# A change to a kernel

A Trainium2 kernel in raw Bass. Each change is traced through the code before it is run; then its result is given, and at the end why.

## The inputs

From the reference program:

~~~python
D_MODEL = 1024
BATCH = 1
SEQ = 256
DEPTH = 2
CHUNK = 64
Q_BLOCK = 128
N_A_LAYERS = DEPTH // 2
N_B_LAYERS = DEPTH - N_A_LAYERS
SSM_GROUP = 16
SSM_GROUPS = D_MODEL // SSM_GROUP
SSM_STATE = 64
DT_MIN = 0.001
DT_MAX = 0.1
N_HEADS = 16
QK_NOPE_DIM = 64
QK_ROPE_DIM = 32
V_HEAD_DIM = 64
Q_LORA_RANK = 256
KV_LORA_RANK = 256
ROPE_THETA = 10000.0
ATTN_SCALE = 1.0 / math.sqrt(QK_NOPE_DIM + QK_ROPE_DIM)
D_FF = ((8 * D_MODEL + 3 * 256 - 1) // (3 * 256)) * 256
EPS = 1e-6
DEPTH_2 = 1
N_META = 16
BLOCK_Q = 128
META_PAD = BLOCK_Q - N_META
ATTN_HEADS = 8
HEAD_DIM = 64
ATTN_WIDTH = ATTN_HEADS * HEAD_DIM
CONV_GROUPS = 8
CONV_WIDTH = 512
CONV_K = 3
D_FF_2 = 2816
NORM_EPS = 1e-6
IN_SPLITS = (ATTN_WIDTH, ATTN_WIDTH, ATTN_WIDTH, ATTN_HEADS,
             CONV_WIDTH, CONV_WIDTH, CONV_WIDTH, D_MODEL, D_MODEL)
IN_COLS = ATTN_WIDTH * 3 + ATTN_HEADS + CONV_WIDTH * 3 + D_MODEL * 2
_drawn_inputs = setup_inputs
def setup_inputs(seed=0):
    out = dict(first_inputs(seed))
    for name, value in second_inputs(seed + 1).items():
        if name != "x":
            out[name + "_2"] = value
    return out
def setup_inputs(seed=0):
    import zlib
    import numpy as np
    out = dict(_drawn_inputs(seed))
    spreads = {}
    factors = {'norm1_g': 8.0,
     'norm2_g': 4.294,
     's5_lam_re': 200.0,
     's5_log_dt': 2.708,
     's5_b_re': 3.537,
     's5_b_im': 3.44,
     's5_c_re': 3.438,
     's5_c_im': 3.49,
     's5_b_glu': 8.0,
     'kv_ada_b': 6.524,
     'kv_norm_g': 8.0,
     'kv_a_norm_g': 8.0,
     'k_nope_norm_g': 8.0,
     'k_rope_norm_g': 8.0,
     'mla_q_norm_g': 8.0,
     'mla_q_nope_norm_g': 8.0,
     'mla_q_rope_norm_g': 8.0,
     'b_forget_2': 95.088,
     'g_ffn2_post_2': 16.714,
     'meta_tokens_2': 6.545,
     'g_ffn1_pre_2': 8.0,
     'g_ffn1_post_2': 8.0,
     'g_mix_pre_2': 4.634,
     'g_mix_post_2': 7.512,
     'g_ffn2_pre_2': 3.071}
    for name, (base, spread) in spreads.items():
        noise = np.random.default_rng([zlib.crc32(name.encode()), seed]).standard_normal(out[name].shape)
        drawn = base * np.exp(spread * noise) if base else spread * noise
        out[name] = __import__('jax').numpy.asarray(drawn.astype(out[name].dtype))
    for name, factor in factors.items():
        out[name] = (out[name] * factor).astype(out[name].dtype)
    return out
~~~

## The kernel

This version passes the check below. Parts that the changes do not touch are left out, as marked.

~~~python
import math
import numpy as np
import concourse.bass as bass
from concourse import mybir
from contextlib import ExitStack
D = 1024
SEQ = 256
NMETA = 16
TALL = SEQ + NMETA
F = 2816
P = 128
KT = D // P
FT = F // P
# ... lines 14 to 21 left out
NCH = SEQ // CHUNK
SCALE1 = 1.0 / math.sqrt(QK1)
SCALE2 = DH2 ** -0.5
QT2 = ((0, 144), (144, 272))
CONV_FROM = NMETA - 2
TCONV = TALL - CONV_FROM
NEG = -1e30
MAGIC = 1.5 * 2.0 ** 23
MAGIC14 = 1.5 * 2.0 ** 9
TWO_PI = 2.0 * math.pi
C1 = 6.28125
C2 = float(np.float32(np.round((TWO_PI - C1) * 2 ** 22) / 2 ** 22))
C3 = TWO_PI - C1 - C2
PI_IN = 3.1415925
SLOTS = 4
SLOTF = KT * 288
# ... lines 38 to 45 stand in the diff
def constants():
    c = np.zeros((P, C_END), np.float32)
    c[:, C_ID:C_ID + P] = np.eye(P)
    c[:, C_ONE1024:C_ONE1024 + P] = 1.0 / D
    c[:, C_ONE256:C_ONE256 + P] = 1.0 / 256
    c[0:NOPE, C_BLK:C_BLK + NOPE] = 1.0 / NOPE
    c[NOPE:QK1, C_BLK + NOPE:C_BLK + QK1] = 1.0 / ROPE
    for j in range(ROPE // 2):
        c[NOPE + ROPE // 2 + j, C_ROT + NOPE + j] = -1.0
        c[NOPE + j, C_ROT + NOPE + ROPE // 2 + j] = 1.0
    r = np.arange(P)
    for q, (at, keys) in enumerate(QT2):
        c[:, C_TRI + at:C_TRI + at + keys] = np.where(np.arange(keys)[None, :] <= (NMETA + q * P + r)[:, None], 0.0, NEG)
    half = (r[:, None] < 64) & (r[None, :] >= 64)
    c[:, C_MASK:C_MASK + P] = np.where(half, NEG, 0.0)
    c[:, C_MASK + 2 * P:C_MASK + 3 * P] = np.where(half, NEG, 0.0)
# ... lines 62 to 80 left out
def build(nc, A, out):
# ... lines 82 to 85 left out
    with ctx:
# ... lines 87 to 98 left out
        STD = sb("STD", [P, 512])
# ... lines 100 to 114 left out
        PS = ctx.enter_context(nc.psum_tensor("PS", [P, 8, 512], fp32))
# ... lines 116 to 125 left out
        WH, at = arena(0, SLOTS, KT * 256, area=PARTS)
        S5_AT = at
        SDH, _ = arena(0, HEADS1, 2 * SEQ)
        HL, at = arena(at, KT, TALL, area=PARTS)
# ... lines 130 to 132 left out
        BRAW, at = arena(S5_AT, 2, PAIRS, GCH)
        BTMP, at = arena(at, 2, PAIRS, GCH)
        CTF, at = arena(LAYER_AT, CHUNK * 2, KT * P)
        KW_AT = at
        KWF, at = arena(KW_AT, CHUNK, KT * P)
        BDK, at = arena(KW_AT, 2, 2 * PAIRS * 32)
        CSET, _ = arena(KW_AT + 2 * KT * P, 4, PAIRS, GCH)
        CIM, _ = arena(LAYER_AT + 6 * KT * P, 2, PAIRS, GCH)
        COS, at = arena(at, 4, KT, NCH)
        SIN, at = arena(at, 4, KT, NCH)
        RMUL, at = arena(at, PAIRS, NCH)
        CTMP, _ = arena(at - 3 * 4 * KT * NCH, 4, PAIRS, GCH)
        WORK, at = arena(at, 4, 512)
        BPOW, _ = arena(at - 4 * 512, 4, PAIRS, GCH)
        LAM, at = arena(at, 8, PAIRS)
        POW, at = arena(at, 2 * CHUNK, PAIRS)
        WPOW, at = arena(at, 2 * CHUNK, PAIRS)
        PTMP, at = arena(at, 4, 64)
        R4, at = arena(at, 2, PAIRS)
# ... lines 152 to 157 stand in the diff
        WORK0, _ = arena(S5_AT, 4, 512)
        CT4, BT4 = ([[t[:, 2 * k + i, :].rearrange("p (k c) -> p k c", c=P) for i in range(2)] for k in range(CHUNK)]
                    for t in (CTF, BTF))
        KW4 = [KWF[:, d, :].rearrange("p (k c) -> p k c", c=P) for d in range(CHUNK)]
        WORK2, _ = arena(2 * KT * 256, 8, 512)
        PC2, PS2 = ([v.rearrange("p (a q j) -> p q a j", a=2, j=NCH) for v in
                     [t[:, 2 * b + i, :] for t, n in ((WORK0, 2), (WORK, 2), (WORK2, 4)) for b in range(n)]] for i in range(2))
        XIN = SQ[:, :, :].rearrange("p a b -> p (a b)")[:, 0:2 * D].rearrange("p (a b) -> p a b", b=D)
        QH, at = arena(LAYER_AT, HEADS1, SEQ)
        KH, at = arena(at, HEADS1, SEQ)
        VT, at = arena(at, 2, HEADS1 * VDIM)
        HK, at = arena(at, KT, SEQ)
        OAH, _ = arena(at - KT * SEQ, KT, SEQ, area=PARTS)
        OAL, at = arena(at, KT, SEQ, area=PARTS)
        CKV, at = arena(at, 2, SEQ)
        QA, at = arena(at, 2, SEQ)
        KR, at = arena(at, 3, SEQ)
        COSQ, at = arena(at, SEQ)
        SINQ, at = arena(at, SEQ)
        SQH, at = arena(at, 2, 2 * SEQ)
        ROT, at = arena(at, 2 * SEQ)
        SM1, at = arena(at, 3, 3 * P)
        PT1, at = arena(at, 2, 3 * P)
        POSF, at = arena(at, 2, SEQ)
        assert at <= ROWS_AT
        POSI, at = arena(at, SEQ)
        assert at <= ROWS_AT
        POSI = POSI.bitcast(i32)
        YB, at = arena(LAYER_AT, KT, TALL)
        MIX_AT = at
        HIDH, at = arena(at, FT, TALL, area=PARTS)
        HIDL, at = arena(at, FT, TALL, area=PARTS)
# ... lines 190 to 197 left out
        at = MIX_AT
        Q2, at = arena(at, 4, SEQ)
        K2, at = arena(at, 4, TALL)
        V2, at = arena(at, 3, HEADS2 * DH2)
        CB, at = arena(at, 4, SEQ)
        CC, at = arena(at, 4, TCONV)
        CU, at = arena(at, 4, TCONV)
        GAT, at = arena(at, 2 * KT, SEQ)
        FROW, at = arena(at, 6, TALL)
        FQ, at = arena(at, 2, HEADS2)
        FB, at = arena(at, HEADS2, 416)
        SM2, at = arena(at, 3, 416)
        PT2, at = arena(at, 2, 640)
        CBH, at = arena(at, 4, SEQ, area=PARTS)
        CBL, at = arena(at, 4, SEQ, area=PARTS)
# ... lines 213 to 230 left out
        AT = {}
        def stream(label, view, kts, c0, c1, width):
            AT[label] = len(UNITS)
            for c in range(c0, c1, width):
                UNITS.append((view[:, kts[0]:kts[1], c:min(c + width, c1)], kts[1] - kts[0], min(width, c1 - c)))
        def stream_ffn(label, gate, g0, up, u0, down):
            AT[label] = len(UNITS)
            UNITS.extend([("ffn", label, None)] * (FT + 16))
            SPLIT.extend(range(AT[label], len(UNITS)))
            FFN[label] = (gate, g0, up, u0, down)
        FFN = {}
        SPLIT = []
        ADA0, ADA1, ADA_KV = w_view("ada_w", 0), w_view("ada_w", 1), w_view("kv_ada_w")
        stream("ada_front", ADA0, (0, KT), 0, ADA_FRONT * 512, 256)
        stream("glu", w_view("s5_w_glu", 0), (0, KT), 0, D, 256)
# ... lines 246 to 252 stand in the diff
        stream("wo", w_view("mla_w_o", 0), (0, KT), 0, D, 256)
        stream_ffn("ffn1", w_view("ffn_w_gate", 1), 0, w_view("ffn_w_up", 1), 0, w_view("ffn_w_down", 1))
        w1 = w_view("w_ffn1_in_2", 0)
        stream_ffn("ffn2", w1, 0, w1, F // 256, w_view("w_ffn1_out_2", 0))
        wi = w_view("w_in_2", 0)
        stream("q2", wi, (0, KT), 0, 512, 256)
        stream("k2", wi, (0, KT), 512, 1024, 256)
        stream("v2", wi, (0, KT), 1024, 1536, 256)
        stream("f2", wi, (0, KT), 1536, 1544, 8)
        stream("cin", wi, (0, KT), 1544, 3080, 256)
        stream("gates", wi, (0, KT), 3080, 5128, 256)
        stream("conv_br", w_view("w_conv_branch_2", 0), (0, 4), 0, D, 512)
        stream("attn_br", w_view("w_attn_branch_2", 0), (0, 4), 0, D, 512)
        stream("w_out", w_view("w_out_2", 0), (0, KT), 0, D, 256)
        w2 = w_view("w_ffn2_in_2", 0)
# ... lines 268 to 285 left out
        names = """unit_done rope_used const_loaded x_loaded meta_loaded vrow_zero vrow_loaded c_loaded s5_loaded b_loaded cm_loaded pos_loaded bf_loaded
            tr_ready tr_used lam_ready lam_used bt_ready bt_used ct_ready ct_used bd_zero cact_ready late_loaded cexp_ready lrow_dve lrow_act
            lam_pow b_pow c_pow ct_exp bd_exp k_ready k_used r_ready turn_low s_done gelu_read ada_sum
            scan_ready z_ready meta_used row_copied ada_cols turn_sin turn_cos xt_ready res_ready norm_sq norm_stat norm_std norm_scaled h_ready
# ... lines 290 to 298 left out
        S = {n: sem(n) for n in names}
# ... lines 300 to 307 left out
        MT = FT // 2
# ... lines 309 to 314 left out
        ADA_LAST = ADA_FRONT + len(ADA_FFN0)
        def ada_unit(s):
            if s < ADA_FRONT:
                return 2 * s
            n = 2 * (s - ADA_LAST)
            return AT["ada_gap"] + n if n < 4 else AT["ada_late"] + n - 4
# ... lines 321 to 330 left out
        def _(sp):
# ... lines 332 to 339 left out
            while u < len(UNITS):
                if u == 2:
                    sp.dma_start(CN[:, C_LATE:], A["consts"][:, C_LATE:]).then_inc(S["late_loaded"], 16)
                if u == SLOTS:
# ... lines 344 to 351 left out
                    for at, parts in ((VAT["q96"], ("mla_q_nope_norm_g", "mla_q_rope_norm_g")),
                                      (VAT["k96"], ("k_nope_norm_g", "k_rope_norm_g"))):
                        for name, c0, n in zip(parts, (0, NOPE), (NOPE, ROPE)):
                            src = A[name] if len(A[name].shape) == 2 else A[name].unsqueeze(0)
                            sp.dma_start(VROW[at % P:at % P + 1, 1, c0:c0 + n], src).then_inc(S["vrow_loaded"], 16)
# ... lines 357 to 366 left out
                if kts == "ffn0":
                    for j in range(MT):
                        pair(j, j, None)
                else:
                    with sp.Fori(0, MT // 2) as i:
                        for q in range(2):
                            pair(i * 2 + q, q, i)
                    pair(MT - 1, MT - 1, None)
                u += 2 * MT
# ... lines 376 to 386 left out
        def _(pool):
# ... lines 388 to 398 left out
            for n in range(2 * len(ADA_FFN0)):
                s, h = ADA_FFN0[n // 2], n % 2
                w, at = (ADA0, s) if s < 12 else (ADA1, s - 12) if s < 24 else (ADA_KV, s - 24)
                if n >= 3:
                    pool.wait_ge(S["ada_sum"], n - 2)
# ... lines 404 to 410 left out
        def _(act):
# ... lines 412 to 425 left out
            def std(n):
# ... lines 427 to 430 left out
                link(nc.scalar.activation(STD[:, 0:T], PS[:, STAT_BANK[n], 0:T], ACT.Ln, bias=eps))
                nc.scalar.activation(RSTD[:, 0:T], STD[:, 0:T], ACT.Exp, scale=-0.5).then_inc(S["norm_std"], 1)
# ... lines 433 to 467 left out
            def silu_ffn(f):
                T, u0, base = FFN_TOK[f], AT[FFNS[f]], MT * f
                def pair(j, p, q, i=None):
# ... lines 471 to 475 left out
                    else:
                        act.wait_ge(S["gate_scaled"], j + (base - MT + 1))
# ... lines 478 to 487 left out
                if f == 0:
                    for j in range(MT):
                        pair(j, j % 2, j)
                    for d in range(4, 16):
                        w_high(u0 + 2 * MT + d)
# ... lines 493 to 498 left out
                for j in range(8, MT):
                    pair(j, j % 2, j)
                for d in range(4, 16):
                    w_high(u0 + 2 * MT + d)
# ... lines 503 to 533 left out
            def row_copy(s):
                act.wait_ge(S["unit_done"], ada_unit(s) + 2)
                if s >= 2:
                    act.wait_ge(S["ada_cols"], s - 1)
                nc.scalar.copy(ROWS[:, s % 2, :], PS[:, 4 if s < ADA_FRONT else 7, :]).then_inc(S["row_copied"], 1)
# ... lines 539 to 655 left out
            nc.scalar.activation(STD[:, :], PS[:, 5, :], ACT.Ln, bias=eps)
            link(nc.scalar.activation(SDH[0:QK1, 0, 0:SEQ], PS[0:QK1, 6, 0:SEQ], ACT.Ln, bias=eps[0:QK1]))
            nc.scalar.activation(STD[:, :], STD[:, :], ACT.Exp, scale=-0.5).then_inc(S["kv_std"], 1)
            nc.scalar.activation(SDH[0:QK1, 0, 0:SEQ], SDH[0:QK1, 0, 0:SEQ], ACT.Exp, scale=-0.5).then_inc(S["kv_std"], 1)
            row_copy(ADA_LAST)
            row_copy(ADA_LAST + 1)
# ... lines 662 to 682 left out
                    if s1 % 4 == 3:
                        sd = SDH[0:rows, s1 - 3:s1 + 1, :]
                        act.wait_ge(S["hp_ln"], s1 + 1)
                        nc.scalar.activation(sd, sd, ACT.Exp, scale=-0.5).then_inc(S["hp_std"], 1)
            for h in range(HEADS1 + 3):
                if h < HEADS1:
                    act.wait_ge(S["smax_ready"], h + 1)
                    q, k = SM1[:, h % 3, 0:P], SM1[:, h % 3, P:3 * P]
                    b = 4 * (h % 3)
                    nc.scalar.activation(q, q, ACT.Exp, bias=SMALL[:, b:b + 1], accum_out=SMALL[:, b + 2:b + 3])
                    nc.scalar.activation(k, k, ACT.Exp, bias=SMALL[:, b + 1:b + 2], accum_out=SMALL[:, b + 3:b + 4])\
                        .then_inc(S["exp_ready"], 1)
                if 2 <= h <= HEADS1 + 1:
                    g = h - 2
                    act.wait_ge(S["pt_ready"], g + 1)
# ... lines 698 to 704 stand in the diff
                    act.wait_ge(S["o_ready"], g + 1)
                    nc.scalar.copy(OAH[:, g // 2, :], PS[:, 4 + g // 2 % 2, 0:SEQ]).then_inc(S["o_hi"], 1)
                    if g >= 9:
                        w_highs("wo", (g - 9) // 2)
            act.wait_ge(S["ada_used"], 2)
            nc.scalar.copy(HH[:, :, SEQ:SEQ + 2], MOD[:, 48 + ADA_SHIFT2:56 + ADA_SHIFT2].unsqueeze(2).broadcast_to([P, KT, 2]))\
                .then_inc(S["shift_hi"], 1)
            for c in range(4):
                gained(3, GS[:, 3, :], 2 * c, 2 * c + 2)
                if c != 2:
                    w_highs("ffn1", c - c // 3)
                squared(3, 2 * c, 2 * c + 2)
            w_highs("ffn1", 3)
            std(3)
            silu_ffn(1)
# ... lines 720 to 791 left out
            link(nc.scalar.activation(STD[:, 0:2], PS[:, STAT_BANK[9]:STAT_BANK[9] + 2, SEQ], ACT.Ln, bias=eps))
            nc.scalar.activation(RSTD[:, 0:2], STD[:, 0:2], ACT.Exp, scale=-0.5).then_inc(S["row_std"], 1)
        @block.vector
        def _(dve):
# ... lines 796 to 825 left out
                x, T = x_of(n), N_TOK[n]
                for m in range(m0, m1):
                    dve.wait_ge(S["norm_hi"], KT * IN_PARTS[n] + m + 1)
                    V.scalar_tensor_tensor(HL[:, m, 0:T], x[:, m, :], gains[:, m:m + 1], HH[:, m, 0:T].bitcast(fp32), MUL, SUB)\
                        .then_inc(S["h_ready"], 1)
            def gains(name):
                return VEC[:, VAT[name]:VAT[name] + KT]
            def w_low(u, i=None, at=None):
                n = SPLIT_AT[u] + 1
                dve.wait_ge(S["w_hi"], n if i is None else i * 4 + n)
                w = width(u if at is None else at)
                V.tensor_tensor(WL[:, u % SLOTS, 0:w], RING[:, u % SLOTS, 0:w], WH[:, u % SLOTS, 0:w].bitcast(fp32), SUB)\
                    .then_inc(S["w_lo"], 1)
            def w_lows(label, *which):
                for n in which:
# ... lines 841 to 850 stand in the diff
                    if k == 0:
                        ins = V.tensor_scalar(acc, ADW[:, n % 3, k % 4, :], CACT[:, k:k + 1], None, MUL)
                    else:
                        ins = V.scalar_tensor_tensor(acc, ADW[:, n % 3, k % 4, :], CACT[:, k:k + 1], acc, MUL, ADD)
                    if k % 4 < 3:
                        link(ins)
                ins.then_inc(S["ada_sum"], 1)
            def ffn(f):
                T, u0, base = FFN_TOK[f], AT[FFNS[f]], MT * f
# ... lines 860 to 866 stand in the diff
                        up = SQ[:, 2 * p:2 * p + 2, 0:T]
                        dve.wait_ge(S["unit_done"], j * 2 + (u0 + 1))
                        if f == 1:
                            V.tensor_copy(GB[:, p, 0:2], PS[:, 4 * p:4 * p + 2, T])
                        V.tensor_tensor(SG[:, p, :, 0:T], PS[:, 4 * p:4 * p + 2, 0:T], by_token, MUL).then_inc(S["gate_scaled"], 1)
                        dve.wait_ge(S["unit_done"], j * 2 + (u0 + 2))
                        if f == 1:
                            V.tensor_copy(GB[:, p, 2:4], PS[:, 4 * p + 2:4 * p + 4, T])
                        V.tensor_tensor(up, PS[:, 4 * p + 2:4 * p + 4, 0:T], by_token, MUL).then_inc(S["up_read"], 1)
                        dve.wait_ge(S["silu_ready"], j + (base + 1))
                        dve.wait_ge(S["up_read"], j + (base - MT + 1))
                        if f == 1:
                            for t in range(2):
                                ins = V.scalar_tensor_tensor(SG[:, p, t, 0:T], up[:, t, :], GB[:, p, 2 + t:3 + t], SG[:, p, t, 0:T], ADD, MUL)
                        else:
# ... lines 882 to 888 left out
                if f == 0:
                    for j in range(MT):
                        pair(j, j % 2, j)
                    return
                rstd(FFN_NORM[f])
                pair(0, 0, 0)
                pair(1, 1, 1)
                with dve.Fori(1, 4) as i:
                    pair(i * 2, 0, 0, i)
                    pair(i * 2 + 1, 1, 1, i)
                for j in range(8, MT):
                    pair(j, j % 2, j)
            def down_used(f, gate_col=None, following=None):
                u0 = AT[FFNS[f]] + 2 * MT
                for m in range(KT):
                    if m % 2 == 0:
                        c = m // 2
                        if c < 3:
# ... lines 907 to 915 stand in the diff
                        dve.wait_ge(S["unit_done"], u0 + 4 * c + 4)
                    T = FFN_TOK[f]
                    y = PS[:, 4 + m % 4, 0:T]
                    if gate_col is None:
                        V.tensor_copy(YB[:, m, 0:T], y).then_inc(S["res_ready"], 1)
                        if f == 3:
                            V.tensor_scalar(H[:, m, 0:T], y, GH[:, 2, m:m + 1], None, MUL).then_inc(S["yg_ready"], 1)
                    else:
                        V.scalar_tensor_tensor(X[:, m, NMETA:], y, MOD[:, gate_col + m:gate_col + m + 1],
                                               X[:, m, NMETA:], MUL, ADD).then_inc(S["res_ready"], 1)
                    if f == 1 and m % 2:
                        rest(4, gains("g_ffn1_pre_2"), m - 1, m + 1)
                    if m % 2 and m < KT - 1:
                        w_low(u0 + 4 * (m // 2) + 7)
            posts = [0]
# ... lines 931 to 980 left out
            def modulation(c0, c1, raw=None):
                link(V.tensor_tensor(MOD[:, c0:c1], PS[:, 7, c0:c1] if raw is None else raw, VEC[:, c0:c1], ADD))
# ... lines 983 to 1043 left out
            dve.wait_ge(S["ada_cols"], 4)
            modulation(0, 16)
# ... lines 1046 to 1129 left out
            w_lows("glu", 2, 3)
            dve.wait_ge(S["ada_cols"], ADA_FRONT)
            modulation(16, 4 * ADA_FRONT)
            gain(1, ADA_SCALE2, VAT["norm2_g"])
            for k, (name, c) in enumerate((("g_ffn1_post_2", 0.5), ("g_mix_post_2", 1.0), ("g_ffn2_post_2", 0.5))):
                ins = V.tensor_scalar(GH[:, k, :], VEC[:, VAT[name]:VAT[name] + KT], c, None, MUL)
            link(ins)
            for m in range(KT):
                dve.wait_ge(S["sig_ready"], m + 1)
                v = SG[:, m // 2 % 2, m % 2, 0:SEQ]
                link(V.tensor_tensor(v, v, SQ[:, m, 0:SEQ], MUL))
                V.scalar_tensor_tensor(X[:, m, NMETA:], v, MOD[:, ADA_GATE1 + m:ADA_GATE1 + m + 1], X[:, m, NMETA:], MUL, ADD)\
                    .then_inc(S["res_ready"], 1)
                if m in (1, 3):
                    w_lows("ffn0", m // 2)
            low(1, GS[:, 1, :], ADA_SHIFT2)
            w_lows("ffn0", 2, 3)
            ffn(0)
            dve.wait_ge(S["ada_cols"], ADA_FRONT + 5)
# ... lines 1149 to 1155 stand in the diff
            rstd(2)
            scaled(2, GS[:, 4, :], HK, "hk_scaled")
            scaled(2, GS[:, 2, :], H, "norm_scaled")
            R = slice(NOPE, QK1)
            dve.wait_ge(S["pos_loaded"], 16)
            link(V.tensor_copy(POSF[R, 0, :], POSI[R, :]))
            link(V.tensor_scalar(POSF[R, 0, :], POSF[R, 0, :], CN[R, C_INV:C_INV + 1], None, MUL))
            link(V.tensor_scalar(POSF[R, 1, :], POSF[R, 0, :], 1.0 / TWO_PI, MAGIC, MUL, ADD))
            link(V.tensor_scalar(POSF[R, 1, :], POSF[R, 1, :], MAGIC, None, SUB))
            for c in (C1, C2, C3):
                link(V.scalar_tensor_tensor(POSF[R, 0, :], POSF[R, 1, :], -c, POSF[R, 0, :], MUL, ADD))
            link(V.tensor_scalar(POSF[R, 0, :], POSF[R, 0, :], PI_IN, -PI_IN, ALU.min, ALU.max))
            V.scalar_tensor_tensor(POSF[R, 1, :], POSF[R, 0, :], -1.0, POSF[R, 0, :], MUL, ALU.max).then_inc(S["rope_ang"], 1)
            dve.wait_ge(S["kv_std"], 2)
            for i in range(2):
                V.scalar_tensor_tensor(CKV[:, i, :], PS[:, i, 0:SEQ], vec("kv_a_norm_g", i), STD[:, 0:SEQ], MUL, MUL)
                V.scalar_tensor_tensor(QA[:, i, :], PS[:, 3 + i, 0:SEQ], vec("mla_q_norm_g", i), STD[:, SEQ:], MUL, MUL)
# ... lines 1173 to 1179 left out
            dve.wait_ge(S["ada_cols"], ADA_LAST + 2)
            modulation(64, 72, PS[:, 6, 384:392])
# ... lines 1182 to 1226 left out
                    ins.then_inc(S["s_sb"], 1)
                    dve.wait_ge(S["s_sb"], h + 1)
                    V.reduce_max(SMALL[:, b:b + 1], v[:, 0:P], AX.X, negate=True)
                    V.reduce_max(SMALL[:, b + 1:b + 2], v[:, P:], AX.X, negate=True).then_inc(S["smax_ready"], 1)
                if h >= 1:
                    g = h - 1
                    v, b = SM1[:, g % 3, :], 4 * (g % 3)
                    dve.wait_ge(S["exp_ready"], g + 1)
                    link(V.reciprocal(SMALL[:, b + 2:b + 4], SMALL[:, b + 2:b + 4]))
                    V.tensor_scalar(v[:, 0:P], v[:, 0:P], SMALL[:, b + 2:b + 3], None, MUL)
                    V.tensor_scalar(v[:, P:], v[:, P:], SMALL[:, b + 3:b + 4], None, MUL).then_inc(S["prob_ready"], 1)
                if h % 2 == 0 and h // 2 + 2 < HEADS1 // 2:
                    rope(h // 2 + 2)
                if h >= 6 and h % 2 == 0:
                    heads_low((h - 6) // 2)
# ... lines 1242 to 1250 stand in the diff
            V.tensor_tensor(HL[:, :, SEQ:SEQ + 2], MOD[:, 48 + ADA_SHIFT2:56 + ADA_SHIFT2].unsqueeze(2).broadcast_to([P, KT, 2]),
                            HH[:, :, SEQ:SEQ + 2].bitcast(fp32), SUB)
            for m in range(KT):
                if m % 2 == 0:
                    dve.wait_ge(S["unit_done"], AT["wo"] + m // 2 + 1)
                V.scalar_tensor_tensor(X[:, m, NMETA:], PS[:, (6 + m) % 8, 0:SEQ], MOD[:, 48 + ADA_GATE1 + m:49 + ADA_GATE1 + m],
                                       X[:, m, NMETA:], MUL, ADD).then_inc(S["res_ready"], 1)
                if m % 2:
                    rest(3, GS[:, 3, :], m - 1, m + 1)
                if m in (1, 3):
                    w_lows("ffn1", m // 2)
            w_lows("ffn1", 2, 3)
            ffn(1)
            down_used(1, 48 + ADA_GATE2, "ffn2")
            w_lows("ffn2", 1, 2, 3)
# ... lines 1266 to 1273 left out
            r_conv = STD[:, CONV_FROM:TALL].unsqueeze(1).broadcast_to([P, 2, TCONV])
            V.tensor_tensor(STD[:, 0:TALL], RSTD[:, :], RSTD[:, :], MUL).then_inc(S["dve_step"], 1)
# ... lines 1276 to 1417 left out
        def _(pe):
            def mm(o, lhsT, rhs, start, stop):
                return nc.tensor.matmul(o, lhsT, rhs, start=start, stop=stop)
# ... lines 1421 to 1423 left out
            def stat(n):
                T = N_TOK[n]
                for m in range(KT):
                    pe.wait_ge(S["norm_sq"], KT * n + m + 1)
                    ins = mm(PS[:, STAT_BANK[n], 0:T], ones1024, SQ[:, m, 0:T], m == 0, m == KT - 1)
                ins.then_inc(S["norm_stat"], 1)
            def linear(u, banks, src, T, first=None, k0=0):
# ... lines 1431 to 1433 left out
                for t, b in enumerate(banks):
                    for k in range(kts):
                        if first is not None and t == 0:
                            pe.wait_ge(S[first[0]], first[1] + k + 1)
                        ins = mm(PS[:, b, 0:T], w[:, k, t * P:(t + 1) * P], src[:, k, 0:T], k == 0, k == kts - 1)
                ins.then_inc(S["unit_done"], 1)
            def keep_busy(n, src, bank=7):
                for k in range(n):
                    mm(PS[:, bank, 0:SEQ], src[:, k % 4, 0:P], src[:, k % 4, 0:SEQ], True, True)
# ... lines 1443 to 1445 left out
            def mm3(o, w, x, start, stop):
                (wh, wl), (xh, xl) = w, x
                mm(o, wl, xh, start, False)
                mm(o, wh, xh, False, False)
                return mm(o, wh, xl, False, stop)
# ... lines 1451 to 1461 left out
            def ada_rows(s):
                if s >= 1:
                    pe.wait_ge(S["row_copied"], s if s < ADA_FRONT else s - len(ADA_FFN0))
                for h in range(2):
# ... lines 1466 to 1468 left out
                    b, c0 = 4 if s < ADA_FRONT else 7, h * 256
                    for k in range(KT):
                        g = slice(32 * (k % 4), 32 * (k % 4) + 32)
                        ins = mm(PS[g, b, c0:c0 + 256], CACT[:, k:k + 1].broadcast_to([P, 32]), w[:, k, :], k < 4, k >= 4)
                    ins.then_inc(S["unit_done"], 1)
            def ada_cols(s):
                if s < ADA_FRONT:
                    b, at = 7, 4 * s
                elif s < ADA_LAST:
                    b, at = 2, SEQ + 4 * (s - ADA_FRONT)
                elif s < ADA_LAST + 2:
                    b, at = 6, 384 + 4 * (s - ADA_LAST)
                else:
                    b, at = 2, 384 + 4 * (s - ADA_LAST - 2)
                from_sums = ADA_FRONT <= s < ADA_LAST
                if from_sums:
                    pe.wait_ge(S["ada_sum"], 2 * (s - ADA_FRONT) + 2)
                else:
# ... lines 1487 to 1495 stand in the diff
                w = [parts(v, KT, 256) for v in (u, u + 1)]
                for k in range(KT):
                    pe.wait_ge(S["h_ready"], first + k + 1)
                    for side in sides:
                        for t in range(2):
                            ins = mm3(PS[:, 2 * side + t, 0:T], [v[:, k, t * P:(t + 1) * P] for v in w[side]],
                                      [v[:, k, 0:T] for v in src], k == 0, k == KT - 1)
                        if k == KT - 1:
                            ins.then_inc(S["unit_done"], 1)
            def ffn(f):
                T, u0, hb = FFN_TOK[f], AT[FFNS[f]], MT * f
                TM = T + 2 if f == 1 else T
                def gate_up(j, q, p, i=None, first=None):
                    if not (isinstance(j, int) and j < 2):
                        if f == 0:
                            pe.wait_ge(S["hid_ready"], j + (hb - 1))
                        else:
                            pe.wait_ge(S["up_read"], j + (hb - MT - 1))
                    for side in range(2):
# ... lines 1515 to 1521 stand in the diff
                        for t in range(2):
                            for k in range(KT):
                                if first is not None and side == 0 and t == 0:
                                    pe.wait_ge(S["h_ready"], first + k + 1)
                                ins = mm3(PS[:, 4 * p + 2 * side + t, 0:TM], [v[:, k, t * P:(t + 1) * P] for v in w],
                                          [v[:, k, 0:TM] for v in (HH, HL)], k == 0, k == KT - 1)
                        ins.then_inc(S["unit_done"], 1)
                if f == 0:
                    gate_up(0, 0, 0, first=KT * FFN_H[f])
                else:
                    if f == 1:
                        pe.wait_ge(S["res_ready"], KT * R_WO + 6)
                    if f == 3:
                        outer(u0, (HH, HL), TM, KT * FFN_H[f], (0, 1))
                    else:
# ... lines 1537 to 1540 left out
                if f == 0:
                    for j in range(2, MT):
                        gate_up(j, j, j % 2)
                else:
                    with pe.Fori(1, MT // 2) as i:
                        gate_up(i * 2, 0, 0, i)
                        gate_up(i * 2 + 1, 1, 1, i)
                    gate_up(MT - 1, MT - 1, 0)
                u0 += 2 * MT
                pe.wait_ge(S["hid_ready"], hb + MT - 1)
                pe.wait_ge(S["hid_lo"], hb + MT - 1)
                def down(c, i, h):
                    u, k0, k1 = u0 + 4 * c + h, DOWN_K[h], DOWN_K[h + 1]
                    split(u, i, 8)
                    w = parts(u, k1 - k0, 256)
                    for t in range(2):
                        for k in range(k0, k1):
                            ins = mm3(PS[:, 4 + 2 * (c % 2) + t, 0:T], [v[:, k - k0, t * P:(t + 1) * P] for v in w],
                                      [v[:, k, 0:T] for v in (HIDH, HIDL)], k == 0, k == FT - 1)
                    ins.then_inc(S["unit_done"], 1)
                if f == 0:
                    for c in range(4):
# ... lines 1563 to 1576 stand in the diff
                        if c >= 2:
                            pe.wait_ge(S["res_ready"], KT * FFN_OUT[f] + 2 * c - 2)
                            pe.wait_ge(S["yg_ready"], 2 * c - 2)
                        for h in range(4):
                            if c == 0 and h == 3:
                                pe.wait_ge(S["hid_lo"], hb + MT)
                            if c == 3 and h == 2:
                                token_major(0, 6)
                            down(c, None, h)
                        if c == 1:
                            for b in range(4):
                                for m in range(4):
                                    t0 = NMETA + (b // 2) * P
                                    ins = nc.tensor.transpose(PS[:, b, m * P:(m + 1) * P], X[:, 4 * (b % 2) + m, t0:t0 + P], ident)
                                ins.then_inc(S["xo_ready"], 1)
                    token_major(6, 8)
                    return
                with pe.Fori(0, 2) as i:
                    for c in range(2):
                        pe.wait_ge(S["res_ready"], i * 4 + (KT * FFN_OUT[f] + 2 * c - 2))
                        for h in range(4):
                            if c == 0 and h == 3:
                                pe.wait_ge(S["hid_lo"], hb + MT)
                            down(c, i, h)
            def token_major(m0, m1):
# ... lines 1602 to 1609 left out
                for m in range(m0, m1):
                    pe.wait_ge(S["norm_sq"], KT * 9 + m + 1)
                    for a in range(2):
                        ins = mm(PS[:, STAT_BANK[9] + a, SEQ:SEQ + 1], SQ[:, m, a * P:(a + 1) * P], ones1024[:, 0:1], m == 0, m == KT - 1)
# ... lines 1614 to 1644 left out
            ada_cols(0)
# ... lines 1646 to 1663 left out
            for k in range(1, 3):
                ada_cols(k)
                ada_rows(k + 1)
                bt_of(k)
            ada_cols(3)
            bt_of(3)
            def b_u(kt):
# ... lines 1671 to 1675 left out
                for a in range(2):
                    for t in range(CHUNK):
                        for q in range(4):
# ... lines 1679 to 1681 left out
                            ins = mm(PS[:, q, at:at + NCH], BT4[CHUNK - 1 - t][a][rows, kt, :], u, t == 0, t == CHUNK - 1)
                ins.then_inc(S["bu_ready"], 1)
            def taps(d):
                pe.wait_ge(S["bd_zero"], 1)
                pe.wait_ge(S["ct_exp"], d + 1)
                if d == 0:
# ... lines 1688 to 1690 left out
                    for b in (5, 6):
                        mm(PS[:, b, :], CN[:, C_MASK + P:C_MASK + 2 * P], CN[:, C_ID:C_ID + 512], True, True)
                else:
                    pe.wait_ge(S["k_used"], d)
                for kt in range(KT):
                    for i in range(2):
                        for q in range(4):
                            rows = slice(32 * q, 32 * q + 32)
                            c0 = kt % 4 * P + 32 * q
                            ins = mm(PS[rows, 5 + kt // 4, c0:c0 + 32], BD[:, i, 4 * kt + q, :], CT4[d][i][:, kt, rows], i == 0, i == 1)
                ins.then_inc(S["k_ready"], 1)
            def y_of(kt):
# ... lines 1703 to 1708 left out
                for d in range(CHUNK):
                    mm(y[:, :, d:], KW4[d][:, kt, :], u[:, :, 0:CHUNK - d], d == 0, False)
                for t in range(CHUNK):
                    for i in range(2):
                        for q in range(4):
                            rows = slice(32 * q, 32 * q + 32)
                            ins = mm(y[rows, 1:, t], CT4[t][i][:, kt, rows], PC2[kt][:, q, i, 0:NCH - 1], False,
# ... lines 1716 to 1720 left out
            ada_cols(4)
            ada_rows(5)
            taps(0)
            ada_cols(5)
# ... lines 1725 to 1727 left out
            for d in range(1, CHUNK):
                ada_cols(5 + d)
                ada_rows(6 + d)
                taps(d)
            ada_cols(9)
# ... lines 1733 to 1744 left out
            for b, (c0, n) in enumerate(((0, P), (P, P), (192, QK1))):
                for k in range(KT):
# ... lines 1747 to 1750 left out
                    ins = mm(PS[0:n, b, 0:SEQ], w[:, k, c0:c0 + n], HK[:, k, :], k == 0, k == KT - 1)
# ... lines 1752 to 1754 left out
            for i, (b, c0) in enumerate(((0, 0), (3, SEQ))):
                for k in range(2):
                    mm(PS[:, 5, c0:c0 + SEQ], ones256, SQ[:, b + k, 0:SEQ], k == 0, k == 1)
            mm(PS[0:QK1, 6, 0:SEQ], blk[0:QK1, 0:QK1], SQ[0:QK1, 2, 0:SEQ], True, True).then_inc(S["kv_stat"], 1)
            ada_rows(ADA_LAST)
            ada_rows(ADA_LAST + 1)
            pe.wait_ge(S["kv_norm"], 1)
            ada_cols(ADA_LAST)
            ada_cols(ADA_LAST + 1)
            mm(PS[0:QK1, 7, 0:SEQ], rot[0:QK1, 0:QK1], KR[0:QK1, 0, :], True, True).then_inc(S["kr_rot"], 1)
            def project(s):
# ... lines 1766 to 1774 left out
                for j in range(2):
                    c0 = (2 * i + j) * per
                    for k in range(2):
                        ins = mm(PS[0:rows, s % 2, j * SEQ:(j + 1) * SEQ], w[:, k, c0:c0 + rows], src[:, k, :], k == 0, k == 1)
                if kv and i == 3:
# ... lines 1780 to 1785 left out
                    for tt in range(2):
                        for k in range(2):
                            ins = mm(PS[:, 6 + tt, :], CKV[:, k, tt * P:(tt + 1) * P], heads[:, k, :, NOPE:], k == 0, k == 1)
# ... lines 1789 to 1793 left out
            def mean_square(s):
# ... lines 1795 to 1798 left out
                mm(PS[0:rows, 2 + s % 2, :], blk[0:rows, 0:rows], SQH[0:rows, s % 2, :], True, True).then_inc(S["hp_stat"], 1)
# ... lines 1800 to 1804 left out
            def rotate(s1):
# ... lines 1806 to 1808 left out
                mm(PS[0:QK1, 6, :], rot[0:QK1, 0:QK1], QH[0:QK1, 2 * s1:2 * s1 + 2, :].rearrange("p a t -> p (a t)"),
                   True, True).then_inc(S["hp_rot"], 1)
            pe.wait_ge(S["v_copied"], 4)
            rotate(0)
            rotate(1)
            for h in range(HEADS1 + 3):
                if h % 2 == 0 and h // 2 + 2 < HEADS1 // 2:
                    rotate(h // 2 + 2)
                if h < HEADS1:
                    pe.wait_ge(S["hp_done"], h // 2 + 1)
                    if h >= 2:
                        pe.wait_ge(S["s_sb"], h - 1)
                    mm(PS[:, S_BANK[h % 2], 0:P], QH[0:QK1, h, 0:P], KH[0:QK1, h, 0:P], True, True)
                    mm(PS[:, S_BANK[h % 2], P:3 * P], QH[0:QK1, h, P:], KH[0:QK1, h, :], True, True).then_inc(S["s_ready"], 1)
                if 2 <= h <= HEADS1 + 1:
                    g = h - 2
# ... lines 1825 to 1831 stand in the diff
                    ins.then_inc(S["pt_ready"], 1)
                if h >= 3:
                    g = h - 3
                    pe.wait_ge(S["pt_copied"], g + 1)
                    if g >= 4:
                        pe.wait_ge(S["o_copied"], g // 2 - 1)
                    r = slice(64 * (g % 2), 64 * (g % 2) + 64)
# ... lines 1839 to 1845 stand in the diff
            pe.wait_ge(S["rope_used"], 8)
            pe.wait_ge(S["s_sb"], HEADS1)
            for c in range(4):
                linear3(AT["wo"] + c, [(6 + 2 * c) % 8, (7 + 2 * c) % 8], (OAH, OAL), SEQ, first=("o_copied", 0) if c == 0 else None)
            ffn(1)
            ffn(2)
            stat(5)
            keep_busy(30, HIDH)
            own = tuple(h[:, :, NMETA:] for h in (HH, HL))
            conv = tuple(h[:, :, CONV_FROM:] for h in (HH, HL))
            outer(AT["q2"], own, SEQ, KT * 5, (0, 1))
            stat(6)
            linear3(AT["k2"], [4, 5], (HH, HL), TALL)
            pe.wait_ge(S["norm_std"], 7)
            linear3(AT["k2"] + 1, [6, 7], (HH, HL), TALL)
# ... lines 1861 to 1881 left out
            def forget_sums(h0):
                for h in (h0, h0 + 1):
                    if h >= 2:
                        pe.wait_ge(S["fb_copied"], h - 1)
                    mm(PS[:, 2 + h % 2, 0:TALL], ident[0:HEADS2, h:h + 1].broadcast_to([HEADS2, P]), FROW[0:HEADS2, 5, :], True, True)\
# ... lines 1887 to 1901 left out
            def scores(h):
# ... lines 1903 to 1906 left out
                for qt, (at, keys) in enumerate(QT2):
                    ins = mm(PS[:, p, at:at + keys], Q2[r, m, qt * P:(qt + 1) * P], K2[r, m, 0:keys], True, True)
                ins.then_inc(S["s2_ready"], 1)
            def turn(g):
# ... lines 1911 to 1913 left out
                for kt, qt, bank, c0 in ((0, 0, 2, 0), (0, 1, 2, P), (1, 1, 2, 2 * P), (2, 0, 3, 0), (2, 1, 3, P)):
                    k0, keys = KEYS[kt]
                    at = QT2[qt][0] + k0
                    ins = nc.tensor.transpose(PS[0:keys, bank, c0:c0 + P], SM2[:, g % 3, at:at + keys], ident)
                ins.then_inc(S["pt2_ready"], 1)
            def values(g):
# ... lines 1920 to 1925 left out
                mm(PS[r, 4, 0:SEQ], V2[:, 0, d], PT2[:, p, 0:SEQ], True, False)
                mm(PS[r, 4, P:SEQ], V2[:, 1, d], PT2[:, p, SEQ:SEQ + P], False, False)
                mm(PS[r, 4, 0:SEQ], V2[0:NMETA, 2, d], PT2[0:NMETA, p, 384:640], False, True).then_inc(S["o2_ready"], 1)
# ... lines 1929 to 1997 left out
~~~

## The check

Each version is built for the chip and then run in the instruction-level simulator with its race detector on. The run must end, and the outputs must be finite and agree with the reference within bounds. A version can fail by a data race, a semaphore race, a deadlock, NaN or inf, wrong values, a read of memory that it has not written, or a refusal by the build. The simulator fills memory that was never written with NaN and refuses most reads of bytes that still belong to an earlier tile.

## Change 1, to the kernel above

~~~diff
--- before.py
+++ after.py
@@ -38,8 +38,8 @@
 ARENA_F = 32960
 DOWN_K = (0, 6, 12, 17, 22)
 ADA_FRONT = 10
-ADA_FFN0 = (10, 11, 24, 25, 26, 27, 12, 13, 14, 15)
-ADA_MLA = (16, 17, 18, 19, 20, 21, 22, 23)
+ADA_FFN0 = (10, 11, 24, 25, 26, 27, 12, 13, 14, 15, 18, 19, 20, 21)
+ADA_MLA = (16, 17, 22, 23)
 C_ID, C_ONE1024, C_T, C_INV, C_EPS, C_HPI, C_ONE, C_SEL, C_HALF = 0, 128, 256, 320, 321, 322, 323, 324, 325
 C_LATE = C_ONE256 = 336
 C_BLK, C_ROT, C_TRI, C_MASK, C_END = 464, 592, 720, 1136, 1520
@@ -152,6 +152,7 @@
         ROWS_AT = ARENA_F - 2 * 512
         assert at <= ROWS_AT, at
         ROWS, _ = arena(ROWS_AT, 2, 512)
+        SUM_ROWS = (ROWS[:, 0, :], ROWS[:, 1, :], STD[:, :])
         LROW = H[:, :, :].rearrange("p a b -> p (a b)").rearrange("p (a b) -> p a b", b=P)
         BD = SQ[:, :, :].rearrange("p a b -> p (a b)")[:, 0:2 * PAIRS * 32].rearrange("p (i k c) -> p i k c", i=2, c=32)
         CRE = SG[:, :, :, :].rearrange("p a b c -> p (a b c)")[:, 0:2 * PAIRS * GCH].rearrange("p (i k c) -> p i k c", i=2, c=GCH)
@@ -246,7 +247,7 @@
         stream_ffn("ffn0", w_view("ffn_w_gate", 0), 0, w_view("ffn_w_up", 0), 0, w_view("ffn_w_down", 0))
         stream("kva", w_view("w_kv_a"), (0, KT), 0, 288, 288)
         stream("dq", w_view("mla_w_dq", 0), (0, KT), 0, 256, 256)
-        stream("ada_gap", ADA1, (0, KT), (ADA_MLA[0] - 12) * 512, (ADA_MLA[2] - 12) * 512, 256)
+        stream("ada_gap", ADA1, (0, KT), (ADA_MLA[0] - 12) * 512, (ADA_MLA[1] - 11) * 512, 256)
         stream("kvb", w_view("w_kv_b"), (0, 2), 0, 2048, 1024)
         stream("uq", w_view("mla_w_uq", 0), (0, 2), 0, 1536, 768)
         stream("ada_late", ADA1, (0, KT), (ADA_MLA[2] - 12) * 512, (ADA_MLA[-1] - 11) * 512, 256)
@@ -698,7 +699,7 @@
                     if g >= 2:
                         act.wait_ge(S["o_ready"], g - 1)
                     nc.scalar.copy(PT1[:, g % 2, :], PS[:, 2 + g % 2, 0:3 * P]).then_inc(S["pt_copied"], 1)
-                if h % 2 == 1 and h <= 11:
+                if h % 2 == 1 and h <= 3:
                     row_copy(ADA_LAST + 2 + h // 2)
                 if h >= 3 and h % 2 == 0:
                     g = h - 3
@@ -841,10 +842,10 @@
                     w_low(AT[label] + n)
             def ada_sum(n):
                 s, h = n // 2, n % 2
-                acc = ROWS[:, s % 2, :]
+                acc = SUM_ROWS[s % 3]
                 dve.wait_ge(ada_loaded[n % 3], 16 * (n // 3 + 1))
                 if h == 0 and s >= 2:
-                    dve.wait_ge(S["ada_cols"], ADA_FRONT + s - 1)
+                    dve.wait_ge(S["ada_cols"], ADA_FRONT + max(s - 2, 0))
                 if h == 1:
                     dve.wait_ge(S["ada_sum"], n)
                 for k in range(4 * h, 4 * h + 4):
@@ -860,7 +861,8 @@
                 by_token = RSTD[:, 0:T].unsqueeze(1).broadcast_to([P, 2, T])
                 def pair(j, p, q, i=None):
                     if f == 0:
-                        ada_sum(j)
+                        for n in range(j + max(j - 3, 0), j + 1 + max(j - 2, 0)):
+                            ada_sum(n)
                         dve.wait_ge(S["silu_ready"], j + (base + 1))
                         ins = V.tensor_tensor(SG[:, p, :, 0:T], SG[:, p, :, 0:T], PS[:, 4 * p + 2:4 * p + 4, 0:T], MUL)
                     else:
@@ -907,9 +909,9 @@
                             for d in range(4 * c + 4, 4 * c + 7):
                                 w_low(u0 + d)
                                 if f == 0 and d < 4 * c + 6:
-                                    ada_sum(MT - 2 * c - 4 + d)
+                                    ada_sum(MT + 4 - 2 * c + d)
                         elif f == 0:
-                            for n in (17, 18, 19):
+                            for n in (25, 26, 27):
                                 ada_sum(n)
                         elif following is not None:
                             w_lows(following, 0)
@@ -1149,7 +1151,7 @@
             modulation(40, 48, PS[:, 2, SEQ:SEQ + 8])
             down_used(0, ADA_GATE2)
             dve.wait_ge(S["ada_cols"], ADA_LAST)
-            for c0, c1, at in ((96, 112, 8), (48, 64, 24)):
+            for c0, c1, at in ((96, 112, 8), (48, 64, 24), (72, 88, 40)):
                 modulation(c0, c1, PS[:, 2, SEQ + at:SEQ + at + c1 - c0])
             gain(2, 48 + ADA_SCALE1, VAT["norm1_g"] + KT)
             link(gain(4, KV_SCALE, VAT["kv_norm_g"]))
@@ -1242,9 +1244,9 @@
             w_lows("wo", 0)
             for k in (6, 7):
                 heads_low(k)
-            dve.wait_ge(S["ada_cols"], ADA_LAST + 8)
+            dve.wait_ge(S["ada_cols"], ADA_LAST + 4)
             dve.wait_ge(S["pt_copied"], HEADS1)
-            modulation(72, 96, PS[:, 2, 384:408])
+            modulation(88, 96, PS[:, 2, 384:392])
             gain(3, 48 + ADA_SCALE2, VAT["norm2_g"] + KT).then_inc(S["ada_used"], 1)
             w_lows("wo", 1, 2, 3)
             dve.wait_ge(S["shift_hi"], 1)
@@ -1487,9 +1489,10 @@
                     pe.wait_ge(S["row_copied"], s + 1 if s < ADA_FRONT else s + 1 - len(ADA_FFN0))
                 if s >= 4:
                     pe.wait_ge(S["ada_used"], 1)
+                row = SUM_ROWS[(s - ADA_FRONT) % 3] if from_sums else ROWS[:, s % 2, :]
                 pick = one if from_sums else CN[:, C_SEL:C_SEL + 1]
                 for m in range(4):
-                    ins = mm(PS[:, b, at + m:at + m + 1], ROWS[:, s % 2, m * P:(m + 1) * P], pick, True, True)
+                    ins = mm(PS[:, b, at + m:at + m + 1], row[:, m * P:(m + 1) * P], pick, True, True)
                 ins.then_inc(S["ada_cols"], 1)
             def outer(u, src, T, first, sides):
                 split(u + sides[-1])
@@ -1515,7 +1518,8 @@
                         u = u0 + 2 * q + side
                         split(u, i)
                         if f == 0 and side == 1 and q >= 2 and q % 2 == 0:
-                            ada_cols(ADA_FRONT + q // 2 - 1)
+                            for s in range(ADA_FRONT + max(q - 4, q // 2 - 1), ADA_FRONT + max(q - 2, q // 2)):
+                                ada_cols(s)
                         if f >= 1 and isinstance(j, int) and j == 1 and side == 1:
                             pe.wait_ge(S["norm_std"], FFN_NORM[f] + 1)
                         w = parts(u, KT, 256)
@@ -1563,14 +1567,14 @@
                         if c >= 2:
                             pe.wait_ge(S["res_ready"], KT * R_FFN0 + 2 * c - 2)
                         for h in range(4):
-                            if c >= 1 and h == 1:
-                                ada_cols(ADA_FRONT + 4 + c)
+                            if h == 1:
+                                ada_cols(ADA_FRONT + 8 + c)
                             if c == 0 and h == 3:
                                 pe.wait_ge(S["hid_lo"], hb + MT)
                             if c == 3 and h == 3:
-                                ada_cols(ADA_FRONT + 8)
+                                ada_cols(ADA_FRONT + 12)
                             down(c, None, h)
-                    ada_cols(ADA_FRONT + 9)
+                    ada_cols(ADA_FRONT + 13)
                     return
                 if f == 3:
                     for c in range(4):
@@ -1825,7 +1829,7 @@
                     pe.wait_ge(S["prob_ready"], g + 1)
                     if g >= 2:
                         pe.wait_ge(S["pt_copied"], g - 1)
-                    if g % 2 == 0 and g <= 10:
+                    if g % 2 == 0 and g <= 2:
                         ada_cols(ADA_LAST + 2 + g // 2)
                     for c in range(3):
                         ins = nc.tensor.transpose(PS[:, 2 + g % 2, c * P:(c + 1) * P], SM1[:, g % 3, c * P:(c + 1) * P], ident)
@@ -1839,7 +1843,7 @@
                     o = 4 + g // 2 % 2
                     mm(PS[r, o, 0:SEQ], VT[:, 0, g * VDIM:(g + 1) * VDIM], PT1[:, g % 2, 0:SEQ], True, False)
                     mm(PS[r, o, P:SEQ], VT[:, 1, g * VDIM:(g + 1) * VDIM], PT1[:, g % 2, SEQ:], False, True).then_inc(S["o_ready"], 1)
-                if h % 2 == 0 and h <= 10:
+                if h % 2 == 0 and h <= 2:
                     ada_rows(ADA_LAST + 2 + h // 2)
                 if h >= 13:
                     keep_busy(8, OAH)
~~~

### Trace

1. The diff in order.
- Constants: `ADA_FFN0` grows from 10 to 14 slabs, `ADA_MLA` shrinks from 8 to 4, so `ADA_LAST` is 24.
- `SUM_ROWS`: three row buffers, the third being `STD`.
- `ada_gap`: the upper column bound is spelled differently.
- ACT `row_copy`: now `h <= 3`.
- `ada_sum`: buffer `s % 3`, wait on `ada_cols` with `max(s - 2, 0)`.
- DVE `pair`: up to two sums per trip.
- `down_used`: sum numbers shifted.
- DVE modulations: 72..88 from bank 2 at SEQ+40, late one 88..96 at 384.
- PE `ada_cols`: row choice; `gate_up` makes up to two calls; the down loop also calls it at c = 0, h = 1.
- PE MLA loop: fewer `ada_cols` and `ada_rows`.

2. Do the slab columns land where they are read? Bank 2 takes index i = s-10 at SEQ+4i. Slabs 10,11 give 0..8 (MOD 40..48), 24..27 give 8..24 (96..112), 12..15 give 24..40 (48..64), and 18..21 give 40..56 (72..88). All agree with the modulation lines. The last column is 256+56 = 312, below 384. s = 24,25 are slabs 16,17 in bank 6. s = 26,27 are slabs 22,23 at bank 2, 384..392, read as MOD 88..96.

3. Do the streams match? `ada_gap` spans 2048..3072, four units of 256, unchanged. `ada_late` spans 5120..6144, four units. `ada_unit(26)` has n = 4, which gives `ada_late + 0`; `ada_unit(27)` gives +2. The MLA calls give s = 26,27 at h = 0,2 for rows, h = 1,3 for copies and g = 0,2 for cols. The final DVE wait is `ADA_LAST + 4` = 28. The counts close.

4. Sum numbering in `pair`: j=0: 0; j=1: 1; j=2: 2; j=3: 3,4; j=6: 9,10; j=9: 15,16; j=10: 17,18. In `down_used`: c=0 with d=4,5 gives 11+4+d = 19,20; c=1 with d=8,9 gives 21,22; c=2 with d=12,13 gives 23,24; c=3 gives 25,26,27. Numbers 0..27 appear once each. The Pool side runs `2 * len(ADA_FFN0)` = 28 with three buffers, and `ada_loaded[n % 3]` follows.

5. PE `ada_cols` numbering: q=2: index 0; q=4: 1; q=6: 2,3; q=8: 4,5; q=10: 6,7. The down loop gives c=0..3 at h=1: 8,9,10,11; then 12 at c=3, h=3, and 13 at the end. The total is 14.

6. Can the two waits lock each other? Sum n=18 (index 9) in pair 10 waits for cols >= 17, index 6, at q=10, which needs sums through 13 from pair 8. Index 7 needs n=15 from pair 9. Sum 20 waits for index 7; sum 22 for index 8; sum 24 for index 9 (c=1, h=1, needs n=19 from the c=0 part); sum 26 for index 10 (c=2, needs n=21). Index 12 needs n=25, issued in the c=3 part before DVE waits for that part's `unit_done`. No cycle.

7. Is the row buffer reuse safe? With three buffers, sum index i overwrites i-3. The wait ADA_FRONT + i-2 means indices 0..i-3 are done. Both sides use (s-10) % 3. `STD` is first overwritten at n=4 in pair 3. Norm 1's `RSTD` exp read `STD` before `norm_std` was posted, and the hidden products depend on it. The last `STD` sum is index 11, read by PE at c=3, h=1, while `std(2)` needs statistics of residuals from c=3's output, later. That closes by PE program order.

8. Bank 2 sharing in `gate_up`. For f=0, p = q%2, so even q uses banks 0..3, and DVE reads `PS[:, 4 * p + 2:4 * p + 4, 0:T]`, banks 2 and 3. Before `ada_cols` at even q, PE has passed `hid_ready >= j + (hb - 1)`, so pair q-2 has read bank 2. Pair q-1 uses banks 4..7. Two calls instead of one stay in the same ordered window. The `start=True` of each call clears bits of bank 2, but the side-1 group begins afterwards. Closed.

9. Is the new call at c=0, h=1 ordered against bank 2 readers? It is `ada_cols(18)`, writing bank 2 at 288..292 on all 128 partitions. Pair 10 has p=0, so its DVE multiply reads banks 2 and 3 on all partitions. PE before the call:
- `hid_ready >= hb + MT - 1` = 10 and `hid_lo >= 10`, which cover pairs 0..9 only.
- `split` of down unit 0. Its body is left out. Units 0..3 are lowered before the FFN and down lows restart at d=4, so eleven pairs lower two units each; unit 22 (down 0) belongs to pair 9.
- `ada_sum >= 18`, which is sum n=17.
- `hid_lo >= hb + MT` comes only at h=3, after the call.

10. Does sum 17 lie after the read? In `pair(10)` the loop runs sums 17 and 18, then `dve.wait_ge(S["silu_ready"], ...)`, then the `tensor_tensor` from `PS[:, 2:4, 0:T]`. The eighteenth increment therefore precedes that read. In the other direction, sum 18 waits for cols >= 17, index 6, not index 8. Nothing orders the PE write and the DVE read of bank 2.

11. A second reader: after `ffn(0)` DVE waits `ada_cols >= ADA_FRONT + 5`, unchanged, then `modulation(40, 48, PS[:, 2, SEQ:SEQ + 8])` reads bank 2. In the old code the next bank 2 write was index 5, needing sum n=11, which DVE issued after this modulation. Now the next is index 8, needing only n=17, issued inside pair 10. This pair is unordered too. Index 9 needs n=19, issued after the modulation, so it is ordered.

12. Does disjointness of columns excuse it? 288..292 is disjoint from 0..256 and from 256..264. The Trainium skill's PSUM page says that a TensorE write and a VectorE access to one bank and quadrant at once raise a collision even at different addresses, and that guarding goes by bank and quadrant. All four quadrants are touched on both sides.

13. The later bank 2 places: index 9..13 writes run after `hid_lo >= hb + MT`. The enlarged modulation waits for `ADA_LAST` = 24, after all of them. The late MLA columns keep the guard `pt_copied >= g-1` at even g for g=2; at g=0 the preceding bank 2 readers sit partly in left-out lines, with that order unchanged.

14. Weighing: indexing, counts, row lifetimes and progress close. The one fault is `ada_cols(18)` at c=0, h=1, against pair 10's read of bank 2 and the modulation that follows it. The values would be right in a schedule without overlap, so the forecast is a PSUM bank conflict reported as a data race. The remaining doubt is whether the detector flags unordered accesses to disjoint columns of one bank.

Verdict before the run: it fails with a data race (chance of passing: 14 in 100).

### Result

The version failed with a data race.

~~~text
PsumBankConflict: PSUM bank conflict (core 0): DVE READ(PS) and the earlier PE WRITE(PS) both use PSUM bank 2, partitions 0-31, and nothing orders them: the earlier instruction is PE instruction #2453 and engine DVE is only synchronized with PE instructions through #2413.
Prior Instruction I-7208 :  PE Matmult out=[dt.float32@PS_set+1315:[[4096, 128], [1, 1]]] in=[dt.float32@CN_set+323:[[1520, 128], [1, 1]], dt.float32@STD_set+384:[[512, 128], [1, 128]]] start_tensor_calc=True stop_tensor_calc=True tile_size=(128, 128) tile_position=(0, 0)  update:S[ada_cols]++1
Current Instruction I-2935 : DVE TensorTensor wait:S[silu_ready]>=11 out=[dt.float32@SG_set:[[1088, 128], [272, 2], [1, 256]]] in=[dt.float32@SG_set:[[1088, 128], [272, 2], [1, 256]], dt.float32@PS_set+1024:[[4096, 128], [512, 2], [1, 256]]] op=AluOpType.mult  update:S[hid_ready]++1
~~~

## Trying a fix

Steps 9 to 11 found it. PS_set+1315 is bank 2, column 291, the last column of `ada_cols(18)`, fed from `STD`; the DVE read at PS_set+1024 is pair 10's multiply. The call must follow that multiply and `modulation(40, 48, ...)`; `hid_lo` alone covers only the first.

~~~diff
--- before.py
+++ after.py
@@ -1568,5 +1568,8 @@
                             pe.wait_ge(S["res_ready"], KT * R_FFN0 + 2 * c - 2)
                         for h in range(4):
-                            if h == 1:
+                            if c == 1 and h == 1:
+                                pe.wait_ge(S["ada_sum"], 20)
+                                ada_cols(ADA_FRONT + 8)
+                            if c >= 1 and h == 1:
                                 ada_cols(ADA_FRONT + 8 + c)
                             if c == 0 and h == 3:
~~~

The twentieth `ada_sum` is posted in `down_used`, after pair 10's multiply and the modulation, so both bank 2 reads precede index 8. Indices keep their order and total 14. Sums 19 and 20 need only index 7, and sum 22 is the first that needs index 8, so no cycle appears. The remaining risk is a fault hidden behind this one, such as the `STD` lifetime or a left-out line; passing is likely. Chance of passing: 85 in 100.

The patched version passed the check.

The run confirms that the patched order passes; it was not run on a chip. The patch cures the fault: the wait for 20 sums puts index 8 behind both bank 2 reads. Index 9 makes the same wait, so only index 8's place is new. That `hid_lo` covers the multiply rests on left-out lines, but the cure does not need it. Given up is the call at `c == 0`: PE now issues index 8 four down units later, just before index 9. The wait was not tested alone.

## Why change 1 failed

The deciding rule is the message's and the Trainium skill's PSUM page: order by bank and quadrant. There, a TensorE write at the same time as a VectorE read collides even at disjoint columns, so a chip can raise `PSUM_COLLISION` and return wrong data to the read. In the earlier kernel the first down call was index 5 at c = 1. Its sum n = 11 was issued in `down_used`, after pair 10 and the modulation.

The trace in hindsight. Steps 9 to 11 decided it: index 8 at c = 0 is released by sum 17, which precedes both reads. Step 9's remark on unit 22 and pair 9 rests on left-out lines; a `split` wait served after pair 10's read would have ordered the two accesses, and the message bears out that nothing does. Step 13's g = 0 case also rests on left-out lines. The doubt in step 14, whether disjoint columns of one bank are flagged, is settled: they are. Step 11's second pair, the modulation of 40..48 against index 8, was not reported; the patched version orders it, because sum 19 is issued after that modulation.

To carry over. When a PE write to a shared PSUM bank is moved earlier or its feeding sums are renumbered, check whether a wait that PE has passed can be met only after the last earlier access by another engine to that bank in the same quadrants, whatever the columns.
